# Expert loop of the MoE phase: earlier token lists and row fetches for coming experts, with the pair one-hot in a different scratch area

A Trainium2 kernel in Tile, reviewed for correctness before it was run.

## The reference

~~~python
import math
import jax, jax.numpy as jnp
from jax import lax
import numpy as np
D_MODEL = 1024
BATCH = 1
SEQ = 256
DEPTH = 1
DEC_BATCH = 8
DEC_SEQ = 4
PAST_LEN = 2048
PAGE_SIZE = 128
D_CONV = D_MODEL // 2
CONV_WIDTH = 31
D_SSM = D_MODEL // 2
SSM_GROUP = 16
SSM_GROUPS = D_SSM // SSM_GROUP
SSM_STATE = 64
N_EXPERTS = 32
TOP_K = 4
D_FF = D_MODEL
SWIGLU_LIMIT = 7.0
SWIGLU_ALPHA = 1.702
DT_MIN = 1e-3
DT_MAX = 1e-1
LN_EPS = 1e-5
DN_ALPHA = (2 * DEPTH) ** 0.25
DN_BETA = (8 * DEPTH) ** -0.25
IN_COLS = 2 * D_CONV + D_SSM + 2 * D_MODEL
kernel_name = "gated_conv_s5_moe_decoder_step"
def layer_norm(x, g, b):
    xf = x.astype(jnp.float32)
    mu = jnp.mean(xf, -1, keepdims=True)
    var = jnp.mean(jnp.square(xf - mu), -1, keepdims=True)
    y = (xf - mu) * lax.rsqrt(var + LN_EPS) * g.astype(jnp.float32) + b.astype(jnp.float32)
    return y.astype(x.dtype)
def conformer_conv(z, buf, w_dw, b_dw, ln_g, ln_b, w_pw, b_pw):
    a, gt = jnp.split(z, 2, axis=-1)
    u = a * jax.nn.sigmoid(gt)
    full = jnp.concatenate([buf.astype(u.dtype), u], axis=1)
    v = lax.conv_general_dilated(
        full, w_dw[:, None, :].astype(u.dtype), window_strides=(1,), padding="VALID",
        dimension_numbers=("NWC", "WIO", "NWC"), feature_group_count=D_CONV) + b_dw
    v = jax.nn.silu(layer_norm(v, ln_g, ln_b))
    return v @ w_pw + b_pw, full[:, -(CONV_WIDTH - 1):]
def _scan_combine(e1, e2):
    a1, b1 = e1
    a2, b2 = e2
    return a2 * a1, a2 * b1 + b2
def s5_layer(u, h0_re, h0_im, lam_re, lam_im, log_dt, b_re, b_im, c_re, c_im, d_skip):
    f32 = jnp.float32
    bsz, L, _ = u.shape
    uf = u.astype(f32).reshape(bsz, L, SSM_GROUPS, SSM_GROUP)
    lam = lax.complex(lam_re.astype(f32), lam_im.astype(f32))
    dt = jnp.exp(log_dt.astype(f32))[:, None]
    lam_bar = jnp.exp(lam * dt)
    b_bar = ((lam_bar - 1.0) / lam)[..., None] * lax.complex(b_re.astype(f32), b_im.astype(f32))
    bu = jnp.einsum('blgh,gph->blgp', uf.astype(jnp.complex64), b_bar)
    h0 = lax.complex(h0_re.astype(f32), h0_im.astype(f32))
    bu = bu.at[:, 0].add(lam_bar * h0)
    a = jnp.broadcast_to(lam_bar, bu.shape)
    _, h = lax.associative_scan(_scan_combine, (a, bu), axis=1)
    c = lax.complex(c_re.astype(f32), c_im.astype(f32))
    y = jnp.real(jnp.einsum('blgp,ghp->blgh', h, c)) + d_skip.astype(f32) * uf
    y = y.reshape(bsz, L, D_SSM).astype(u.dtype)
    h_last = h[:, -1]
    return y, jnp.real(h_last).astype(h0_re.dtype), jnp.imag(h_last).astype(h0_im.dtype)
def mixer(h, conv_buf, h0_re, h0_im, p):
    z = h @ p['w_in'] + p['b_in']
    z_conv = z[..., :2 * D_CONV]
    z_ssm = z[..., 2 * D_CONV:2 * D_CONV + D_SSM]
    g_conv = jax.nn.sigmoid(z[..., 2 * D_CONV + D_SSM:2 * D_CONV + D_SSM + D_MODEL])
    g_ssm = jax.nn.sigmoid(z[..., 2 * D_CONV + D_SSM + D_MODEL:])
    conv_out, new_buf = conformer_conv(z_conv, conv_buf, p['w_dw'], p['b_dw'], p['conv_ln_g'],
                                       p['conv_ln_b'], p['w_pw'], p['b_pw'])
    y, new_re, new_im = s5_layer(z_ssm, h0_re, h0_im, p['lam_re'], p['lam_im'], p['log_dt'],
                                 p['b_re'], p['b_im'], p['c_re'], p['c_im'], p['d_skip'])
    yg = jax.nn.gelu(y)
    ssm_out = (yg @ p['w_sv'] + p['b_sv']) * jax.nn.sigmoid(yg @ p['w_sg'] + p['b_sg'])
    merged = g_conv * conv_out + g_ssm * ssm_out
    return merged @ p['w_out'] + p['b_out'], new_buf, new_re, new_im
def moe(h, w_r, b_r, w1, b1, w2, b2):
    shp = h.shape
    t = h.reshape(-1, D_MODEL)
    logits = (t @ w_r + b_r).astype(jnp.float32)
    top_val, top_idx = lax.top_k(logits, TOP_K)
    gates = jax.nn.softmax(top_val, axis=-1)
    comb = jnp.einsum('tk,tke->te', gates,
                      jax.nn.one_hot(top_idx, N_EXPERTS, dtype=jnp.float32)).astype(h.dtype)
    out = jnp.zeros_like(t)
    for e in range(N_EXPERTS):
        gu = t @ w1[e] + b1[e]
        g = jnp.minimum(gu[:, :D_FF], SWIGLU_LIMIT)
        up = jnp.clip(gu[:, D_FF:], -SWIGLU_LIMIT, SWIGLU_LIMIT)
        act = g * jax.nn.sigmoid(SWIGLU_ALPHA * g) * (up + 1.0)
        out = out + comb[:, e:e + 1] * (act @ w2[e] + b2[e])
    return out.reshape(shp)
def block(x, c, conv_buf, h0_re, h0_im, p):
    mod = (jax.nn.silu(c) @ p['w_ada'] + p['b_ada'])[:, None, :]
    sh1, sc1, g1, sh2, sc2, g2 = jnp.split(mod, 6, axis=-1)
    h = x * (1.0 + sc1) + sh1
    m, new_buf, new_re, new_im = mixer(h, conv_buf, h0_re, h0_im, p)
    x = layer_norm(DN_ALPHA * x + g1 * m, p['ln1_g'], p['ln1_b'])
    h = x * (1.0 + sc2) + sh2
    f = moe(h, p['w_router'], p['b_router'], p['w1'], p['b1'], p['w2'], p['b2'])
    x = layer_norm(DN_ALPHA * x + g2 * f, p['ln2_g'], p['ln2_b'])
    return x, new_buf, new_re, new_im
def setup_inputs(seed: int = 0) -> dict:
    key = jax.random.key(seed)
    ks = iter(jax.random.split(key, 64))
    f32 = jnp.float32
    def nrm(shape, scale):
        return scale * jax.random.normal(next(ks), shape, f32)
    L = DEPTH
    G, P, H = SSM_GROUPS, SSM_STATE, SSM_GROUP
    inputs = {
        'x_prompt': nrm((BATCH, SEQ, D_MODEL), 1.0),
        'x_sample': nrm((DEC_BATCH, DEC_SEQ, D_MODEL), 1.0),
        'state_conv': nrm((L, DEC_BATCH, CONV_WIDTH - 1, D_CONV), 1.0),
        'state_ssm_re': nrm((L, DEC_BATCH, G, P), 1.0),
        'state_ssm_im': nrm((L, DEC_BATCH, G, P), 1.0),
        'c_prompt': nrm((BATCH, D_MODEL), 1.0),
        'c_sample': nrm((DEC_BATCH, D_MODEL), 1.0),
        'w_ada': nrm((L, D_MODEL, 6 * D_MODEL), 0.5 * D_MODEL ** -0.5),
        'b_ada': nrm((L, 6 * D_MODEL), 0.02),
        'w_in': nrm((L, D_MODEL, IN_COLS), D_MODEL ** -0.5),
        'b_in': nrm((L, IN_COLS), 0.02),
        'w_dw': nrm((L, CONV_WIDTH, D_CONV), CONV_WIDTH ** -0.5),
        'b_dw': nrm((L, D_CONV), 0.02),
        'conv_ln_g': 1.0 + nrm((L, D_CONV), 0.02),
        'conv_ln_b': nrm((L, D_CONV), 0.02),
        'w_pw': nrm((L, D_CONV, D_MODEL), D_CONV ** -0.5),
        'b_pw': nrm((L, D_MODEL), 0.02),
        'lam_re': -0.5 + nrm((L, G, P), 0.01),
        'lam_im': jnp.broadcast_to(jnp.pi * jnp.arange(P, dtype=f32), (L, G, P)) + nrm((L, G, P), 0.01),
        'log_dt': jax.random.uniform(next(ks), (L, G), f32, math.log(DT_MIN), math.log(DT_MAX)),
        'b_re': nrm((L, G, P, H), (2.0 * H) ** -0.5),
        'b_im': nrm((L, G, P, H), (2.0 * H) ** -0.5),
        'c_re': nrm((L, G, H, P), (2.0 * P) ** -0.5),
        'c_im': nrm((L, G, H, P), (2.0 * P) ** -0.5),
        'd_skip': nrm((L, G, H), 1.0),
        'w_sv': nrm((L, D_SSM, D_MODEL), D_SSM ** -0.5),
        'b_sv': nrm((L, D_MODEL), 0.02),
        'w_sg': nrm((L, D_SSM, D_MODEL), D_SSM ** -0.5),
        'b_sg': nrm((L, D_MODEL), 0.02),
        'w_out': nrm((L, D_MODEL, D_MODEL), DN_BETA * D_MODEL ** -0.5),
        'b_out': nrm((L, D_MODEL), 0.02),
        'ln1_g': 1.0 + nrm((L, D_MODEL), 0.02),
        'ln1_b': nrm((L, D_MODEL), 0.02),
        'w_router': nrm((L, D_MODEL, N_EXPERTS), D_MODEL ** -0.5),
        'b_router': nrm((L, N_EXPERTS), 0.01),
        'w1': nrm((L, N_EXPERTS, D_MODEL, 2 * D_FF), D_MODEL ** -0.5),
        'b1': nrm((L, N_EXPERTS, 2 * D_FF), 0.02),
        'w2': nrm((L, N_EXPERTS, D_FF, D_MODEL), DN_BETA * D_FF ** -0.5),
        'b2': nrm((L, N_EXPERTS, D_MODEL), 0.02),
        'ln2_g': 1.0 + nrm((L, D_MODEL), 0.02),
        'ln2_b': nrm((L, D_MODEL), 0.02),
    }
    return inputs
def reference(x_prompt, x_sample, state_conv, state_ssm_re, state_ssm_im, c_prompt, c_sample,
              w_ada, b_ada, w_in, b_in, w_dw, b_dw, conv_ln_g, conv_ln_b, w_pw, b_pw,
              lam_re, lam_im, log_dt, b_re, b_im, c_re, c_im, d_skip,
              w_sv, b_sv, w_sg, b_sg, w_out, b_out, ln1_g, ln1_b,
              w_router, b_router, w1, b1, w2, b2, ln2_g, ln2_b):
    xp, xs = x_prompt, x_sample
    conv_p, re_p, im_p, conv_s, re_s, im_s = [], [], [], [], [], []
    for l in range(DEPTH):
        p = {
            'w_ada': w_ada[l], 'b_ada': b_ada[l], 'w_in': w_in[l], 'b_in': b_in[l],
            'w_dw': w_dw[l], 'b_dw': b_dw[l], 'conv_ln_g': conv_ln_g[l], 'conv_ln_b': conv_ln_b[l],
            'w_pw': w_pw[l], 'b_pw': b_pw[l], 'lam_re': lam_re[l], 'lam_im': lam_im[l],
            'log_dt': log_dt[l], 'b_re': b_re[l], 'b_im': b_im[l], 'c_re': c_re[l], 'c_im': c_im[l],
            'd_skip': d_skip[l], 'w_sv': w_sv[l], 'b_sv': b_sv[l], 'w_sg': w_sg[l], 'b_sg': b_sg[l],
            'w_out': w_out[l], 'b_out': b_out[l], 'ln1_g': ln1_g[l], 'ln1_b': ln1_b[l],
            'w_router': w_router[l], 'b_router': b_router[l], 'w1': w1[l], 'b1': b1[l],
            'w2': w2[l], 'b2': b2[l], 'ln2_g': ln2_g[l], 'ln2_b': ln2_b[l],
        }
        zbuf = jnp.zeros((xp.shape[0], CONV_WIDTH - 1, D_CONV), xp.dtype)
        zre = jnp.zeros((xp.shape[0], SSM_GROUPS, SSM_STATE), state_ssm_re.dtype)
        xp, nb, nr, ni = block(xp, c_prompt, zbuf, zre, zre, p)
        conv_p.append(nb.astype(state_conv.dtype)); re_p.append(nr); im_p.append(ni)
        xs, nb, nr, ni = block(xs, c_sample, state_conv[l], state_ssm_re[l], state_ssm_im[l], p)
        conv_s.append(nb.astype(state_conv.dtype)); re_s.append(nr); im_s.append(ni)
    return (xp, xs, jnp.stack(conv_p), jnp.stack(re_p), jnp.stack(im_p),
            jnp.stack(conv_s), jnp.stack(re_s), jnp.stack(im_s))
_first_inputs = setup_inputs
def setup_inputs(seed=0):
    import zlib
    import numpy as np
    out = dict(_first_inputs(seed))
    spreads = {}
    factors = {'b_dw': 8.0,
     'conv_ln_g': 117.641,
     'conv_ln_b': 123.512,
     'b_pw': 31.976,
     'lam_re': 74.976,
     'b_sv': 113.859,
     'w_sg': 10.86,
     'b_sg': 200.0,
     'b_out': 24.894,
     'b_router': 24.693,
     'b1': 26.25,
     'b2': 8.0,
     'ln2_g': 20.103,
     'ln2_b': 19.127,
     'c_re': 4.919,
     'c_im': 6.829,
     'd_skip': 3.037,
     'w_sv': 3.021}
    for name, (base, spread) in spreads.items():
        noise = np.random.default_rng([zlib.crc32(name.encode()), seed]).standard_normal(out[name].shape)
        drawn = base * np.exp(spread * noise) if base else spread * noise
        out[name] = __import__('jax').numpy.asarray(drawn.astype(out[name].dtype))
    for name, factor in factors.items():
        out[name] = (out[name] * factor).astype(out[name].dtype)
    return out
_narrow_inputs = setup_inputs
def setup_inputs(seed=0):
    out = dict(_narrow_inputs(seed))
    wider = {'conv_ln_g': 3.06,
     'b_pw': 7.18,
     'lam_re': 4.11,
     'b_sg': 3.86,
     'b_out': 3.04,
     'ln2_g': 3.06,
     'ln2_b': 3.05}
    for name, times in wider.items():
        mean = out[name].mean()
        out[name] = (mean + times * (out[name] - mean)).astype(out[name].dtype)
    return out
_drawn_inputs = setup_inputs
def setup_inputs(seed=0):
    import zlib
    import numpy as np
    out = dict(_drawn_inputs(seed))
    spreads = {}
    factors = {'conv_ln_b': 2.782}
    for name, (base, spread) in spreads.items():
        noise = np.random.default_rng([zlib.crc32(name.encode()), seed]).standard_normal(out[name].shape)
        drawn = base * np.exp(spread * noise) if base else spread * noise
        out[name] = __import__('jax').numpy.asarray(drawn.astype(out[name].dtype))
    for name, factor in factors.items():
        out[name] = (out[name] * factor).astype(out[name].dtype)
    return out
~~~

## The kernel before

This version passed the check below.

Parts that the change does not touch are left out, as marked.

~~~python
import concourse.bass as bass
from concourse import mybir
F32 = mybir.dt.float32
I32 = mybir.dt.int32
U32 = mybir.dt.uint32
BF16 = mybir.dt.bfloat16
F32R = mybir.dt.float32r
AF = mybir.ActivationFunctionType
ALU = mybir.AluOpType
PSUM = bass.MemoryType.PSUM
P = 128
LEAD, KEEP = 2, 4
ON = {"B00": "V", "B01": "V", "B20": "V", "B21": "V", "B31": "V", "C10": "V", "C11": "V", "C20": "V", "C21": "V", "C30":
      "V", "C31": "V", "C40": "V", "C41": "V", "H2": "G", "L11": "V", "M0": "G", "M1": "G", "M2": "G", "R00": "V", "R01": "G",
      "R11": "G", "R21": "G", "R31": "G", "T00": "V", "T01": "A", "T02": "V", "T03": "A", "T10": "V", "T11": "A", "T20": "V",
      "T21": "A", "T30": "V", "T32": "V", "U01": "A", "U02": "V", "U03": "V", "U11": "A", "U12": "V", "U22": "V", "U23": "V",
      "U30": "G", "U32": "V", "W0": "V", "W2": "V", "W4": "V", "a0": "G", "a2": "G", "b01": "V", "b02": "V", "b03": "V", "b11":
      "V", "b20": "V", "b21": "V", "b22": "V", "b23": "V", "b30": "G", "b32": "G", "b33": "V", "g2": "G", "l2": "G", "l5": "G",
      "l6": "G", "m5": "V", "m7": "V", "n31": "G", "n33": "G", "n51": "G", "o0": "V", "o2": "V", "o3": "V", "o6": "V", "o7": "V",
      "p2": "G", "p6": "G", "pw4": "V", "q10": "G", "q11": "G", "q12": "G", "q15": "G", "q2": "G", "q5": "G", "q9": "G", "s1":
      "G", "sg2": "G", "sv0": "G", "x0": "V", "x1": "V", "x2": "V", "x3": "V", "y00": "A", "y10": "A", "y12": "A", "y21": "V",
      "y22": "A", "y31": "V", "z0": "V", "z1": "V", "z2": "V", "z3": "V", "z4": "V", "z6": "V"}
ORDER = """C3 w0 C2 C0 W0 C1 s0 s1 w1 W1 s2 w2 W2 s3 U0 g0 U1 U3 U2 w3 m t C4 a0 D3 W3 S0 r m D1 S1 S2 L0 D1 R0 L1 R1 m m g1 R2 a1 T m
# ... lines 24 to 27 left out
MED = {"hh0": 0, "mg0": 0, "hh1": 1, "mg1": 1, "cb": 2, "mgh0": 2, "cs": 3, "mgh1": 3, "bb": 4, "H0": 4, "ge": 4, "sq": 4,
       "vh": 4, "xsq0": 4, "H1": 5, "yh": 5, "xa0": 5, "zs": 6, "rs": 6, "xa1": 6, "U": 7, "sv2": 7,
       "xsq1": 7, "b1m": 2, "v": 8, "hm0": 8, "scr": 7, "r4": 9, "yx": 9, "hm1": 9}
SBUF = 212 * 1024 - 4352
MAGIC = 12582912.0
TWO_PI = 6.283185
ALPHA = 2.0 ** 0.25
EPS = 1e-5
ENG = mybir.EngineType
NE = 32
NB = 9
TAIL = 0
NONE = 512
class Mem:
    def __init__(self, nc, size):
        nc.alloc_sbuf_tensor("sbuf", (P, size // 4), F32, side="right")
# ... lines 44 to 47 left out
class Region:
# ... lines 49 to 55 left out
    def reserve(self, tag, size, bufs=1):
        if tag not in self.tags:
            self.tags[tag] = [self.take(size) for _ in range(bufs)]
        return self.tags[tag]
# ... lines 60 to 66 left out
class Slots:
    def __init__(self, mem, offs, words):
        self.mem, self.ready, self.words, self.held = mem, list(offs), words, {}
    def get(self, name, at=0):
        assert self.ready and name not in self.held, (name, list(self.held))
        self.held[name] = self.ready.pop(self.ready.index(at) if at else 0)
        return self.view(name, name)
# ... lines 74 to 77 left out
def front(tc, A, O, cst, wr, mo, ms, fp, pm, hp, hl, h2, h2d, cm, posm, cnt, modd, rsc, b1h):
# ... lines 79 to 82 left out
    def psum(name, bufs=4, tag="mm"):
        return pm.tile([P, 512], F32, tag=tag, bufs=bufs, name=name)
    def tr(name):
        return psum(name, 3, "tr")
    def small(shape, name, dt=F32, r=fp):
        return r.tile(shape, dt, name)
# ... lines 89 to 100 left out
    def h512(name):
        return fp.tile([P, 512], F32, tag="sg", bufs=2, name=name)
# ... lines 103 to 110 left out
    def wsplit(name, x, half, k, e):
        hi = fp.tile([P, 1024], F32, tag="hi", bufs=3, name=f"{name}h{half}")
# ... lines 113 to 115 left out
    def mm3(out, w, x, ks=None, late=False):
        n = len(w)
        for k in ks or range(n):
            (wh, wl), (xh, xl) = ([a.bitcast(F32R) for a in p] for p in (w[k], x[k]))
            nc.tensor.matmul(out, wh, xh, start=k == 0, stop=False)
            nc.tensor.matmul(out, wh, xl, start=False, stop=False)
            if not late:
                nc.tensor.matmul(out, wl, xh, start=False, stop=k == n - 1)
        for k in range(n) if late else ():
# ... lines 125 to 130 left out
    V = nc.vector
# ... lines 132 to 245 left out
    Q = [slot("Qre").rearrange("p (a s c) -> p a s c", a=16, s=4),
# ... lines 247 to 257 left out
    G = ((slice(0, 64), slice(0, 16)), (slice(64, 128), slice(16, 32)))
# ... lines 259 to 280 left out
    H = [med(f"H{i}", (16, 73)) for i in range(2)]
# ... lines 282 to 284 left out
    W = [slot(f"W{i}").rearrange("p (a q) -> p a q", a=16) for i in range(2)]
# ... lines 286 to 315 left out
    def weights():
        for nm in ORDER:
# ... lines 318 to 323 left out
            elif s == "q":
                yield nm, "w_in", 6 + j // 2, j % 2, 8
            elif s == "o" and j % 2 == 0:
                for n in ("sg", "sv"):
                    yield f"{n}{j}", f"w_{n}", j // 4, j // 2 % 2, 4
            elif s == "p" and j in (0, 2, 4, 6):
                yield f"pw{j}", "w_pw", j // 4, j // 2 % 2, 4
        for j in range(8):
            yield f"o{j}", "w_out", j // 2, j % 2, 8
    loads, nw, seen, md_n = [], 0, set(), 0
    for nm in ORDER:
        if nm == "m" and md_n % 9 < 8:
            loads.append((nw, 1, "w_ada", 8 + md_n // 9 * 8 + md_n % 9))
        md_n += nm == "m"
# ... lines 338 to 340 left out
    for i, (nm, n, b, *_) in enumerate(halves):
        if (n, b) not in seen:
            seen.add((n, b))
            loads.append((i - LEAD, 0, n, b))
# ... lines 345 to 347 left out
    def pump(n=None, b=None):
        while loads and (len(wr.ready) > KEEP or n and (n, b) not in loaded):
            m, i = loads.pop(0)
            t = loaded[m, i] = slot(f"{m}{i}")
            nc.sync.dma_start(t, A[m][i] if m != "w_ada" else A[m][0, i % 8 * P:(i % 8 + 1) * P, i // 8 * 2048:(i // 8 + 1) * 2048])
        return loaded.get((n, b))
    ws, todo, half = {}, iter(halves), {}
    def ahead(n=1):
        for _ in range(n):
            x = next(todo, None)
# ... lines 358 to 369 left out
    for k in range(10):
        if k < 8:
# ... lines 372 to 375 left out
            else:
                e.tensor_scalar(x, x, md0[:, 8 + k, 0:1], md0[:, k, 0:1], op0=ALU.mult, op1=ALU.add)
        if k % 2 and k > 2:
            n = (k - 3) // 2
            split(hp[n], hh[n // 2][:, n % 2 * 2:n % 2 * 2 + 2], hl[n], on(f"M{n}"))
# ... lines 381 to 396 left out
    def proj(nm, x=hx, ps=None, ks=None):
        ps = ps or psum(f"z{nm}")
        h, l, _ = ws[nm]
        mm3(ps[:, 0:288], [(h[:, k], l[:, k]) for k in range(8)], x, ks, nm == "s0")
        if not ks or 7 in ks:
            used(nm)
        return ps[:, 0:288]
    ahead(3)
    cb = med("cb", (4, 286))
    cs = med("cs", (4, 8, 34))
# ... lines 407 to 412 left out
    U = med("U", (16, 72))
    X = {}
    def st_s(j):
        ps = proj(f"s{j}")
        nc.scalar.activation(zs[:, j], ps, AF.Identity, bias=vcol("b_in", 8 + j))
        ahead()
    def st_w(n):
        X[f"w{n}"] = [w_tr(i, tr(f"tW{i}")) for i in (2 * n, 2 * n + 1)]
# ... lines 421 to 435 left out
    def st_g(j):
        pg = proj(f"g{j}")
        X["sg"] = h512(f"sgl{j}")[:, 0:288]
        nc.scalar.activation(X["sg"], pg, AF.Sigmoid, bias=vcol("b_in", 4 + j))
        ahead()
    def st_a(j):
        pa, sg = proj(f"a{j}"), X["sg"]
        V.scalar_tensor_tensor(cb[:, j, 30:286], pa[:, 0:256], vcol("b_in", j), sg[:, 0:256], op0=ALU.add, op1=ALU.mult)
        V.scalar_tensor_tensor(cs[:, j, :, 30:34], pa[:, 256:288].rearrange("p (s i) -> p s i", i=4), vcol("b_in", j),
                               sg[:, 256:288].rearrange("p (s i) -> p s i", i=4), op0=ALU.add, op1=ALU.mult)
        ahead()
    def st_e(_):
        g.dma_start(O["conv_s"], cs[:, :, :, 4:34])
        g.dma_start(O["conv_p"], cb[:, :, 256:286])
    v = []
    def vt_(j):
        if not v:
            v.append(med("v"))
        return v[0][:, j, 0:256] if isinstance(j, int) else v[0][:, j, 0:256]
# ... lines 455 to 460 left out
    def conv1(j, n):
        for k in range(31):
            t = fp.tile([P, n, 256], F32, tag="tap", bufs=2, name=f"tap{k}") if k else vt_(slice(j, j + n))
# ... lines 464 to 489 left out
    def gt(j):
        j = (j + 8) % 16
        if j // 6 not in gts:
            gts[j // 6] = slot(f"gt{j // 6}")
        return gts[j // 6][:, (j % 6) * 288:(j % 6) * 288 + 288]
    def st_q(j):
        ps = proj(f"q{j}")
        nc.scalar.activation(gt(j), ps, AF.Sigmoid, bias=vcol("b_in", 12 + j))
        ahead()
        X["gates"] = X.get("gates", 0) + 1
        if X["gates"] == 16:
# ... lines 501 to 504 left out
    def st_S(n):
# ... lines 506 to 511 left out
        S = []
        for i in range(2):
            ps = psum(f"S{a0}_{i}")
            for a in range(na):
                nc.tensor.matmul(ps[:, a * 72:a * 72 + 72], W[i][:, a0 + a], U[:, a0 + a], start=True, stop=True)
            S.append(ps[:, 0:na * 72].rearrange("p (a n) -> p a n", a=na))
        sl = slice(a0, a0 + na)
# ... lines 519 to 584 left out
    def st_T(_):
        ps, T, dg = psum("T"), X["T"], X["dg"]
        pv = ps.rearrange("p (j q) -> p j q", j=4)
        for j in range(4):
            for n in range(5):
                for r in range(4):
# ... lines 591 to 594 left out
                    elif n == 2:
                        nc.tensor.matmul(o[:, 0:32], ident[0:32, 0:32], dg[:, a], start=False, stop=True, **pos)
                    else:
                        nc.tensor.matmul(o[:, 32:P], bq[:, n - 3, a], clt[n - 3][:, a, 0:3].rearrange("p k c -> p (k c)"),
# ... lines 599 to 603 left out
    def st_y(r):
# ... lines 605 to 607 left out
        for j in range(4):
            a = 4 * j + r
            nc.tensor.matmul(ps[:, j], X["T"][:, a], U[:, a], start=True, stop=False)
            for i in range(2):
                nc.tensor.matmul(ps[:, j], clt[i][:, a].rearrange("p k c -> p (k c)"), H[i][:, a, 0:72], start=False, stop=i == 1)
# ... lines 613 to 637 left out
    def proj4(nm, j, x):
# ... lines 639 to 642 left out
        if j % 2:
            used(f"{nm}{j - 1}")
            ahead()
        return ps[:, 0:288]
    def mg(j):
# ... lines 648 to 704 left out
    M = (P, P, 32)
# ... lines 706 to 714 left out
    def st_I(_):
# ... lines 716 to 723 left out
        X["h2b"] = fp.tile([P, 2, 1024], F32, "h2b", "tab")
# ... lines 725 to 727 left out
    def st_h(i):
        m = M[i + 1]
        for h in range(2):
            ps = psum(f"h2b{i}_{h}")
            for k in range(4):
                nc.tensor.matmul(ps[0:m, k * P:k * P + P], X["bb"][i][:, 4 * h + k], ident, start=True, stop=True)
            nc.scalar.copy(X["h2b"][0:m, i, 512 * h:512 * h + 512], ps[0:m])
        ps = psum(f"lgb{i}")
# ... lines 736 to 820 left out
    for j in range(8):
        ps = first[j][:, 0:288] if j < 3 else proj(f"o{j}", mp)
        ahead()
        xj = xa[j // 4][:, j % 4]
        V.scalar_tensor_tensor(xj[:, 0:256], ps[:, 0:256], g1c[:, j, 0:1], xj[:, 0:256], op0=ALU.mult, op1=ALU.add)
        ts = late.tile([P, 8, 4], F32, tag="ts", bufs=2, name=f"ts{j}")
# ... lines 827 to 858 left out
    for i, r in enumerate((cst["pm32"][:, 0:1], cst["pm32"])):
        for t in range(3):
            nc.tensor.matmul(ps[0:M[t], 96 + t:97 + t] if i == 0 else ps[0:M[t], 32 * t:32 * t + 32], ev[i][:, t * P:t * P + M[t]], r,
                             start=True, stop=True)
    nc.scalar.activation(rsc[:, 0:2], ps[:, 96:98], AF.Sqrt, bias=cst["eps"])
    nc.scalar.activation(rsc[0:32, 2:3], ps[0:32, 98:99], AF.Sqrt, bias=cst["eps"][0:32])
# ... lines 865 to 896 left out
    to_rows(0, 1)
    nc.tensor.matmul(ps, tri, msk, start=True, stop=False)
    nc.tensor.matmul(ps[:, 1:3], ones[:, 0:1].to_broadcast([P, P]), msk[:, 0:1].to_broadcast([P, 2, 32]), start=False, stop=False)
    nc.tensor.matmul(ps[:, 2], ones[:, 0:1].to_broadcast([P, P]), msk[:, 1], start=False, stop=True)
    V.tensor_copy(cnt[32:33], ps[32:33, 2])
    V.scalar_tensor_tensor(posm, ps, 1.0, msk, op0=ALU.add, op1=ALU.mult)
# ... lines 903 to 920 left out
def moe(tc, sb, wring, pm, ident, iotaj, h2, h2d, h2off, cm, posm, cnt, b1s3, sel, place, acc, accs, w1, w2, tail, pre, ln_rows, first, final):
# ... lines 922 to 926 left out
    def bank(tag, name):
        return pm.tile([P, 512], F32, tag=tag, bufs=1, name=name)
    o_ac, o_g1, o_sg, o_ht, o_yp, o_y1, o_g, o_gst, o_ac2, o_atx, o_tab = (
        place[n] for n in ("acts", "g1", "sg", "ht", "ysp", "y1", "G", "gst", "acts2", "atx", "tab"))
    acts = [at_(o + 1024 * j, [P, 256], f"acts{2 * i + j}") for i, o in enumerate((o_ac, o_ac2, o_ac2 + 2048)) for j in range(2)]
    ats = [at_(o + 1024 * j, [P, 256], f"at{2 * i + j}") for i, o in enumerate((o_sg, o_atx)) for j in range(2)]
    gs, gsx = (at_(h2off + 4096 * i, [P, 1024], f"gs{i}") for i in range(2))
    ht, htx = at_(o_ht, [P, 8, P], "ht"), at_(h2off + 8192, [P, 8, P], "htx")
    tabs = [(t[:, 0:2], t[:, 2:3].bitcast(U32)) for t in (at_(o_tab + 32 * i, [P, 3], f"tab{i}") for i in range(5))]
    ysp = at_(o_yp, [P, 1024], "ysp")
    ysx = at_(o_y1, [P, 1024], "ysx")
    wt = {}
    b1v = b1s3.rearrange("p (u c n) -> p u c n", u=2, c=4)
    todo = [(e, i) for e in range(NE) for i in range(12)]
    at = (NE - 1) * 12 + TAIL
    todo[at:at] = [(NE, i) for i in range(len(tail))]
    def load(n):
        for e, i in todo[:n]:
            t = wring.get(f"w_{e}_{i}").rearrange("p (h d) -> p h d", h=2)
            if e == NE:
                tail[i](t)
            elif i < 8:
# ... lines 949 to 953 left out
    def done(e, ks):
        wring.free(*(f"w_{e}_{k}" for k in ks))
        load(len(ks))
    def onehot(e, lo=None, o=o_g):
        s = at_(o, [P, 3, P], f"S_{e}_{lo}")
        if lo is None:
# ... lines 960 to 966 left out
    def lists(e, s, tab, pair):
        nm, n = f"_{e}_{pair}", 4 if pair else 2
        (tf, ti), ps = tab, pm.tile([P, 512], F32, tag="m", bufs=2, name=f"li_{e}_{pair}")
# ... lines 970 to 973 left out
        for i in range(2) if pair else ():
            nc.vector.tensor_copy(tf[64 * i:64 * i + 64, 1:2], ps[64 * i:64 * i + 64, 2 * i:2 * i + 1])
        if not pair:
            nc.vector.tensor_copy(tf[:, 1:2], ps[:, 0:1])
    def fetch(g, tab):
        nc.gpsimd.indirect_dma_start(out=g, out_offset=None, in_=h2d, in_offset=bass.IndirectOffsetOnAxis(ap=tab[1], axis=0),
                                     bounds_check=287, oob_is_err=False)
    def columns(nm, gs=gs):
        for h in range(2):
            tp = pm.tile([P, 4, P], F32, tag="m", bufs=2, name=f"gt{nm}_{h}")
            for i in range(4):
                nc.tensor.transpose(tp[:, i], gs[:, P * (4 * h + i):P * (4 * h + i) + P], ident)
            (nc.vector.tensor_copy if h else nc.scalar.copy)(ht[:, 4 * h:4 * h + 4], tp)
    def columns_x(nm, m):
        r = slice(64 * m, 64 * m + 64)
        tp = pm.tile([P, 8, 64], F32, tag="m", bufs=2, name=f"gt{nm}")
# ... lines 990 to 1000 left out
    def ff1_mm(e, h, w, outs, fill={}):
        for c, (o, tp) in enumerate(outs):
            nc.tensor.matmul(o, sel[0:96, e:e + 1].to_broadcast([96, w]), b1v[0:96, :, c, :], start=True, stop=False, tile_position=tp)
        for k in range(8):
            if k in fill:
# ... lines 1006 to 1009 left out
    def ff1(e, b, fill={}):
        gu = bank("ABC"[b and 1 + b % 2], f"gu_{e}_{b}")
        outs = [(gu[32 * c:32 * c + 32, :].rearrange("p (u n) -> p u n", u=2), (0, 32 * c)) for c in range(4)]
        h = htx[:, :, 32 * b - 64:32 * b - 32] if b > 1 else ht[:, :, 64 * (e % 2) + 32 * b:64 * (e % 2) + 32 * b + 32]
# ... lines 1014 to 1017 left out
        for m, (a, t) in enumerate(bs):
            for h in range(2):
                o = 256 * m + 128 * h
                nc.tensor.transpose(tp[:, o:o + P], a[:, h * P:h * P + P], ident)
        for m, (a, t) in enumerate(bs):
            nc.scalar.copy(t, tp[:, 256 * m:256 * m + 256])
    def ff2(e, b, ys, r, fill={}):
        y = bank("CBA"[b and 1 + b % 2], f"y_{e}_{b}")
        at = ats[b if b < 2 else 2 + b % 2]
        for kt in range(8):
            if kt in fill:
                fill[kt]()
            c, h = kt // 2, kt % 2
            for q in range(4):
                nc.tensor.matmul(y[32 * q:32 * q + 32, 0:256], at[:, h * P + 32 * c:h * P + 32 * c + 32],
                                 wt[e][8 + c][:, h, 256 * q:256 * q + 256], start=kt == 0, stop=kt == 7, tile_position=(0, 32 * q))
        for q in range(4):
            i, s = slice(32 * q, 32 * q + 32), slice(256 * q, 256 * q + 256)
            if e + 1 == NE and b < 2:
                nc.vector.tensor_tensor(wt[NE][0][r:r + 32, 0, s], y[i, 0:256], wt[NE][1][i, 0, s], op=ALU.mult)
            (nc.vector.tensor_copy if q % 2 and b else nc.scalar.copy)(ys[r:r + 32, s], y[i, 0:256])
    def gates(o, nm, tab):
        g = at_(o, [P, 288], f"gst{nm}")
        nc.vector.tensor_scalar(g, iotaj[:, 0:288], tab[0][:, 0:1], tab[0][:, 1:2], op0=ALU.is_equal, op1=ALU.mult)
        return g
    def scatter(nm, gst, ys, gated=False):
        for t in range(2):
            for n in range(2):
                sc = pm.tile([P, 512], F32, tag="sc", bufs=2, name=f"sc{nm}_{t}_{n}")
                nc.tensor.matmul(sc, gst[:, t * P:t * P + P], ys[:, n * 512:n * 512 + 512], start=True, stop=True)
                a = acc[:, t, n * 512:n * 512 + 512]
                if gated:
                    u = at_(o_g1, [P, 512], f"u{nm}_{t}_{n}")
                    nc.vector.tensor_tensor(u, sc, wt[NE][1][:, 0, n * 512:n * 512 + 512], op=ALU.mult)
                    sc = u
                nc.vector.tensor_tensor(a, a, sc, op=ALU.add)
        ss = pm.tile([P, 512], F32, tag="sc", bufs=2, name=f"ss{nm}")
        for c in range(4):
            nc.tensor.matmul(ss[32 * c:32 * c + 32, 0:256], gst[:, 256:288], ys[:, c * 256:c * 256 + 256],
                             start=True, stop=True, tile_position=(0, 32 * c))
        ss = ss[:, 0:256]
        if gated:
            u = at_(o_atx, [P, 256], f"us{nm}")
            nc.vector.tensor_tensor(u, ss, wt[NE][1][:, 1, 256:512], op=ALU.mult)
            ss = u
        nc.vector.tensor_tensor(accs, accs, ss, op=ALU.add)
    def more(e, reg):
        nm, tab = f"_{e}_m", tabs[4]
        lists(e, onehot(e, 192), tab, 0)
        fetch(gsx, tab)
        def part(m):
            columns_x(f"{nm}{m}", m)
            gu = [bank("BC"[i], f"gu{nm}{m}_{i}") for i in range(2)]
            ff1_mm(e, htx[:, :, 64 * m:64 * m + 64], 64,
                   [(gu[c // 2][64 * (c % 2):64 * (c % 2) + 64, :].rearrange("p (u n) -> p u n", u=2), (0, 64 * (c % 2))) for c in range(4)])
            for i in range(2):
                silu(f"{nm}{m}_{i}", ats[2 + i], gu[i], i)
            act_tr(f"{nm}{m}", list(zip(ats[2:], ats[:2])))
            y = bank("B", f"y{nm}{m}")
            for kt in range(8):
                c, h = kt // 2, kt % 2
                for q in range(2):
                    nc.tensor.matmul(y[64 * q:64 * q + 64, :], ats[c // 2][:, h * P + 64 * (c % 2):h * P + 64 * (c % 2) + 64],
                                     wt[e][8 + c][:, h, 512 * q:512 * q + 512], start=kt == 0, stop=kt == 7, tile_position=(0, 64 * q))
            for q in range(2):
                nc.scalar.copy(ysx[64 * m:64 * m + 64, 512 * q:512 * q + 512], y[64 * q:64 * q + 64, :])
        part(0)
        with tc.If(reg > 256):
            part(1)
        scatter(nm, gates(o_atx, nm, tab), ysx, e + 1 == NE)
    def hint(e, reg, half, b):
        tc.mark_branch_hint_location(f"{half}{e}_{b}", hint=reg > 32 * b, engines=engs)
    def tokens(e):
        reg = nc.values_load(cnt[32:33, e:e + 1], engines=with_pool, min_val=0, max_val=288)
        hint(e, reg, "a", 1)
        return reg
    def rest(e, reg, half, f, b=1):
        with tc.If(reg > 32 * b, label=f"{half}{e}_{b}"):
            if b < 5:
                hint(e, reg, half, b + 1)
            end = f(b)
            if b < 5:
                rest(e, reg, half, f, b + 1)
            if end:
                end()
    def ph1(e, reg):
        def f(b):
            if b in (2, 4):
                columns_x(f"_{e}_{b}", b // 2 - 1)
            ff1(e, b)
            if b == 5:
                with tc.If(reg > 192):
                    more(e, reg)
        rest(e, reg, "a", f)
        hint(e, reg, "b", 1)
        ff1(e, 0, {5: lambda: act_tr(f"_{e}_1", [(acts[1], ats[1])])})
    def ph2(e, reg):
        def f(b):
            end, fill = None, {}
            if b == 2:
                nm = f"_{e}_x"
                gst = gates(o_g, nm, tabs[2 + e % 2])
                def end():
                    scatter(nm, gst, ysx, e + 1 >= NE)
            if b < 5:
                fill[4] = lambda: act_tr(f"_{e}_{b + 1}", [(acts[b + 1], ats[2 + (b + 1) % 2])])
            ff2(e, b, *((ysp, 64 * (e % 2) + 32) if b == 1 else (ysx, 32 * b - 64)), fill)
            return end
        rest(e, reg, "b", f)
        return None if e + 1 == NE else tokens(e + 1)
    steps = pre()
    load(len(wring.ready))
    def step(n=1):
        for _ in range(n):
            if "xa" in wring.held and next(steps, 0) == 0:
                load(1)
    with tc.manual_schedule(engines={ENG.PE, ENG.DVE, ENG.Activation, ENG.Pool}):
        s, sx = onehot(0, o=o_sg), onehot(0, 64)
        reg = tokens(0)
        for h in range(2):
            g = pm.tile([P, 512], F32, tag="m", bufs=2, name=f"ga{h}")
            for t in range(3):
                nc.tensor.matmul(g, s[:, t], h2[:, t, 512 * h:512 * h + 512], start=t == 0, stop=t == 2)
            (nc.vector.tensor_copy if h else nc.scalar.copy)(acc[:, 0, 512 * h:512 * h + 512], g)
        columns("_0", acc[:, 0])
        lists(0, s, tabs[0], 1)
        lists(0, sx, tabs[2], 0)
        for t in (accs, ysp[0:64], ysx, *acts[1:], acc, gsx, gs):
            nc.gpsimd.memset(t, 0.0)
        fetch(gsx, tabs[2])
        for e in range(NE):
            last, j = e + 1 == NE, e // 2
            if not last:
                s = onehot(e + 1, 64)
            ph1(e, reg)
            done(e, range(8))
            if e % 2 == 0 and e:
                scatter(f"_{e}", gst, ysp)
            if not last:
                lists(e + 1, s, tabs[2 + (e + 1) % 2], 0)
                fetch(gsx, tabs[2 + (e + 1) % 2])
            reg = ph2(e, reg)
            if e:
                step()
            if e == 1 or e and e % 2 == 0:
                gst = gates(o_gst, f"_{e}", tabs[j % 2])
            if e % 2 == 0 and e + 2 < NE:
                lists(e + 2, onehot(e + 2), tabs[(j + 1) % 2], 1)
                fetch(gs, tabs[(j + 1) % 2])
            if e == NE - 2:
                x, g = wt[NE]
                for t in range(2):
                    nc.gpsimd.tensor_tensor(acc[:, t], acc[:, t], g[:, 0], op=ALU.mult)
                    nc.gpsimd.tensor_tensor(acc[:, t], acc[:, t], x[:, t], op=ALU.add)
                nc.gpsimd.tensor_tensor(accs, accs, g[:, 1, 256:512], op=ALU.mult)
                nc.gpsimd.tensor_tensor(accs, accs, g[:, 1, 0:256], op=ALU.add)
            if last:
                nc.gpsimd.tensor_tensor(wt[NE][0][0:64, 0], ysp[0:64], wt[NE][1][0:64, 0], op=ALU.mult)
                ln_rows()
            act_tr(f"_{e}", [(acts[0], ats[0])])
            if last:
                nc.scalar.activation(at_(o_g, [P, 1], "sqrt"), ident[:, 0:1], AF.Sqrt)
                p1 = first("")
            elif e % 2:
                columns(f"_{e + 1}")
            ff2(e, 0, ysp, 64 * (e % 2))
            done(e, range(8, 12))
            if last:
                final("", p1, gst, wt[NE][0][:, 0], ysp, wt[NE][1])
            if e == 0:
                step(3)
                nc.gpsimd.memset(ysp[64:128], 0.0)
def kernel_body(tc, A, O, ring):
    nc = tc.nc
    mem = Mem(nc, SBUF)
    cp = Region(mem, 0, 33 * 1024 + 512)
    with tc.tile_pool(name="dram", bufs=1, space=bass.MemoryType.DRAM) as dr:
        cc = cp.tile([P, 480], F32, name="consts")
        nc.scalar.dma_start(cc, A["params"][:, 0:480])
        ones = cp.tile([P, 4], F32, name="ones")
        nc.vector.memset(ones, 1.0)
        eps = cp.tile([P, 1], F32, name="eps")
        nc.vector.memset(eps, EPS)
        cst = {"ident": cc[:, 0:128], "iota": cc[:, 128:448], "pm32": cc[:, 448:480], "ones": ones, "eps": eps, "lga": cp.tile([P, 16], F32, name="lga")}
        o = cp.take(12288)
        hp, hl = ([mem.at(o + 2304 * i, [P, 2, 288], F32, f"{n}{i}") for i in range(4)] for n in ("hp", "hl"))
        h2off = o
        h2 = mem.at(h2off, [P, 3, 1024], F32, "h2")
        cm = cp.tile([P, 3, 32, 2], F32, name="cm")
        comb = cm[:, :, :, 0]
        posm = cp.tile([P, 3, 32], F32, name="posm")
        cnt = cp.tile([P, 32], I32, name="cnt")
        sel = cp.tile([P, 32], BF16, name="sel")
        nc.vector.tensor_copy(sel, cc[:, 448:480])
        rsc = cp.tile([P, 3], F32, name="rsc")
        b1h = cp.tile([P, 2048], BF16, name="b1h")
        h2d = dr.tile([288, 1024], F32, name="h2d")
        modd = dr.tile([9, 1024], F32, name="modd")
        x1d = dr.tile([256, 1024], F32, name="x1d")
        xsd = dr.tile([P, 256], F32, name="xsd")
        wr = Slots(mem, [cp.take(0) + 8192 * i for i in range(ring)], 2048)
        o = cp.lo + 8192 * ring
        fp, sb = Region(mem, o, SBUF), Region(mem, o, SBUF)
        mo = [fp.take(4672) for _ in range(4)]
        fp.reserve("hi", 4096, 3)
        fp.reserve("tap", 2048, 2)
        m6 = [fp.take(4672) for _ in range(6)]
        mo += [m6[i] for i in (0, 4, 5, 1, 2, 3)]
        fp.reserve("tab", 8192)
        ms = Slots(mem, mo, 1168)
        with tc.tile_pool(name="fps", bufs=1, space=PSUM) as pm:
            with tc.manual_schedule(engines={ENG.PE, ENG.DVE, ENG.Activation, ENG.Pool}):
                xa, lga = front(tc, A, O, cst, wr, mo, ms, fp, pm, hp, hl, h2, h2d, cm, posm, cnt, modd, rsc, b1h)
        with tc.tile_pool(name="mps", bufs=1, space=PSUM) as pm:
            place = {}
            def put(end, **sizes):
                for n, size in sizes.items():
                    place[n] = sb.take(size)
                assert sb.lo <= end, (sb.lo, end)
                sb.lo = end
            wr.ready += [sb.take(8192) for _ in range((m6[4] - sb.lo) // 8192)]
            put(m6[4], acts=2048, accs=1024, G=1536)
            wr.ready.append(sb.take(8192))
            wr.get("xa", m6[4])
            put(m6[5] + 4672, gst=1152)
            put(SBUF, acts2=4096, atx=2048, acc=8192, ysp=4096, y1=4096, g1=2048, ht=4096, sg=2048, tab=160)
            acc = mem.at(place["acc"], [P, 2, 1024], F32, "acc")
            accs = mem.at(place["accs"], [P, 256], F32, "accs")
            b2s = mem.at(place["ysp"], [96, 1024], F32, "b2")[64:96]
            nc.gpsimd.dma_start(b2s, A["b2"][0])
            ident = cst["ident"]
            def pre():
                ps = pm.tile([P, 512], F32, tag="m", bufs=2, name="cbt")
                for t in range(3):
                    nc.tensor.transpose(ps[0:32, t * P:t * P + P], comb[:, t, :], ident)
                cbt = mem.at(place["sg"], [96, 288], F32, "cbts")[64:96]
                nc.scalar.copy(cbt, ps[0:32, 0:288])
                for t in range(2):
                    for n in range(2):
                        ps = pm.tile([P, 512], F32, tag="sc", bufs=2, name=f"b2_{t}_{n}")
                        nc.tensor.matmul(ps, cbt[:, t * P:t * P + P], b2s[:, n * 512:n * 512 + 512], start=True, stop=True)
                        a = acc[:, t, n * 512:n * 512 + 512]
                        nc.vector.tensor_tensor(a, a, ps, op=ALU.add)
                ps = pm.tile([P, 512], F32, tag="sc", bufs=2, name="b2_s")
                for c in range(4):
                    nc.tensor.matmul(ps[32 * c:32 * c + 32, 0:256], cbt[:, 256:288], b2s[:, c * 256:c * 256 + 256],
                                     start=True, stop=True, tile_position=(64, 32 * c))
                nc.vector.tensor_tensor(accs, accs, ps[:, 0:256], op=ALU.add)
                yield
                ps = pm.tile([P, 512], F32, tag="sc", bufs=2, name="rsb")
                dg = mem.at(place["G"], [P, 3, P], F32, "dg")
                for t in range(3):
                    m = P if t < 2 else 32
                    nc.vector.tensor_scalar(dg[0:m, t, 0:m], ident[0:m, 0:m], rsc[0:m, t:t + 1], None, op0=ALU.mult)
                    nc.tensor.matmul(ps[:, t * P:t * P + m], ones[0:m, 0:1].to_broadcast([m, P]), dg[0:m, t, 0:m], start=True, stop=True)
                for j in range(8):
                    x = xa[j // 4][:, j % 4]
                    nc.vector.tensor_tensor(x, x, ps[:, 0:288], op=ALU.mult)
                    nc.gpsimd.tensor_scalar(x, x, lga[:, j:j + 1], lga[:, 8 + j:9 + j], op0=ALU.mult, op1=ALU.add)
                yield
                ys = mem.at(place["acts2"], [P, 1024], F32, "x1s")
                for t in range(2):
                    for h in range(2):
                        ps = pm.tile([P, 512], F32, tag="m", bufs=2, name=f"tx{t}_{h}")
                        for i in range(4):
                            nc.tensor.transpose(ps[:, i * P:i * P + P], xa[h][:, i, t * P:t * P + P], ident)
                        nc.scalar.copy(ys[:, 512 * h:512 * h + 512], ps)
                    nc.scalar.dma_start(x1d[t * P:t * P + P], ys)
                    if t:
                        break
                    ps = pm.tile([P, 512], F32, tag="m", bufs=2, name="txs")
                    xs = mem.at(place["G"], [P, 256], F32, "x1ss")
                    for j in range(8):
                        c, i = j // 2, j % 2
                        nc.tensor.matmul(ps[32 * c:32 * c + 32, i * P:i * P + P], xa[j // 4][:, j % 4, 256:288], ident,
                                         start=True, stop=True, tile_position=(0, 32 * c))
                    nc.scalar.copy(xs, ps[:, 0:256])
                    nc.scalar.dma_start(xsd, xs)
                    yield
# ... lines 1297 to 1309 left out
            H = [slice(0, 512), slice(512, 1024)]
# ... lines 1311 to 1313 left out
            def psum(name, tag):
                return pm.tile([P, 512], F32, tag=tag, bufs=1 + (len(tag) > 1), name=name)
            def first(nm):
                p1 = [psum(f"s1{h}{nm}", "AB"[h]) for h in range(2)]
                for h in range(2):
                    nc.tensor.matmul(p1[h], ident, acc[:, 1, H[h]], start=True, stop=False)
                return p1
            def final(nm, p1, gst, ysg, ys, g):
                V = nc.vector
# ... lines 1323 to 1326 left out
                u = mem.at(place["g1"], [P, 256], F32, "ul")
                def share(t, h, ps, first=True):
                    nc.tensor.matmul(ps, gst[:, t * P:t * P + P], ysg[:, H[h]], start=first, stop=True)
                def rstd(mv, var):
                    nc.scalar.activation(mv[:, 2:3], var, AF.Sqrt, bias=eps)
                    return lambda: V.reciprocal(mv[:, 2:3], mv[:, 2:3])
                def norm(out, s, mv, gg, bb):
                    V.scalar_tensor_tensor(out, s, mv[:, 0:1], gg, op0=ALU.subtract, op1=ALU.mult)
                    V.scalar_tensor_tensor(out, out, mv[:, 2:3], bb, op0=ALU.mult, op1=ALU.add)
                def norm_p(out, s, mv, gg, bb, first=True):
                    if first:
                        V.tensor_scalar(mv[:, 3:4], mv[:, 0:1], mv[:, 2:3], -1.0, op0=ALU.mult, op1=ALU.mult)
# ... lines 1339 to 1345 left out
                for c in range(4):
                    nc.tensor.matmul(ss[32 * c:32 * c + 32, 0:256], gst[:, 256:288], ys[:, c * 256:c * 256 + 256],
                                     start=True, stop=True, tile_position=(0, 32 * c))
                for h in range(2):
                    share(1, h, p1[h], False)
# ... lines 1351 to 1364 left out
                mm = psum(f"fm{nm}", "sc")
                nc.tensor.matmul(mm[:, 0:1], m4, sq[:, 8:9], start=True, stop=True)
                V.bn_stats(sts[1][:, 0], p1[0])
                mv = mvs[2]
# ... lines 1369 to 1374 left out
                mm = psum(f"fv{nm}", "sc")
                nc.tensor.matmul(mm[:, 0:1], m4, sq[:, 11:12], start=True, stop=True)
                r1()
                r2 = rstd(mv, mm[:, 0:1])
# ... lines 1379 to 1387 left out
_RAW = ['x_prompt', 'x_sample', 'w_ada', 'w_router', 'b_router',
        'w1', 'b1', 'w2', 'b2', 'ln2_g', 'ln2_b']
_OUT = [('y_prompt', (1, 256, 1024)), ('y_sample', (128, 256)), ('states', (128, 2, 16, 9)),
        ('conv_s', (128, 4, 8, 30)), ('conv_p', (128, 4, 30))]
_RING = 12
def _layout(I):
# ... lines 1394 to 1403 left out
    parts = [np.eye(128), np.broadcast_to(np.arange(320), (128, 320)), np.tile(np.eye(32), (4, 1)),
             np.triu(np.ones((128, 128)), 1),
             c.T.reshape(8, 128, 9).transpose(1, 0, 2).reshape(128, 72),
             gp(I['lam_re'][0]), gp(I['lam_im'][0]), gp(np.repeat(I['log_dt'][0], 64)), np.tile(I['d_skip'][0].reshape(16, 32).T, (4, 1))]
# ... lines 1408 to 1415 left out
    L = {n: I[n] for n in _RAW}
# ... lines 1417 to 1431 left out
def kernel(**inputs):
# ... lines 1433 to 1438 left out
    for name, a in _layout({n: np.asarray(v) for n, v in inputs.items()}).items():
        arrays[f"in_{name}_dram"] = a
        A[name] = nc.dram_tensor(f"in_{name}_dram", a.shape, mybir.dt.from_np(a.dtype), kind="ExternalInput").ap()
    for name, shape in _OUT:
        O[name] = nc.dram_tensor(f"out_{name}_dram", shape, F32, kind="ExternalOutput").ap()
# ... lines 1444 to 1448 left out
~~~

## The change

The change takes token-list building off the critical path of the expert loop. The pair one-hot for experts e+3 and e+4 is built at the end of each odd trip in the idle `ysx` bytes. Its list and its gather into `gs` are issued at the top of the next even trip, so the gather overlaps both expert phases. The list for the next expert's overflow tokens also moves ahead of `ph1`, right after its one-hot.

~~~diff
--- before.py
+++ after.py
@@ -1144,27 +1144,32 @@
         lists(0, sx, tabs[2], 0)
         for t in (accs, ysp[0:64], ysx, *acts[1:], acc, gsx, gs):
             nc.gpsimd.memset(t, 0.0)
         fetch(gsx, tabs[2])
+        ahead, sp = True, onehot(2, o=o_y1)
         for e in range(NE):
             last, j = e + 1 == NE, e // 2
             if not last:
                 s = onehot(e + 1, 64)
+            if ahead:
+                lists(e + 2, sp, tabs[(j + 1) % 2], 1)
+                fetch(gs, tabs[(j + 1) % 2])
+            if not last:
+                lists(e + 1, s, tabs[2 + (e + 1) % 2], 0)
             ph1(e, reg)
             done(e, range(8))
             if e % 2 == 0 and e:
                 scatter(f"_{e}", gst, ysp)
             if not last:
-                lists(e + 1, s, tabs[2 + (e + 1) % 2], 0)
                 fetch(gsx, tabs[2 + (e + 1) % 2])
             reg = ph2(e, reg)
             if e:
                 step()
             if e == 1 or e and e % 2 == 0:
                 gst = gates(o_gst, f"_{e}", tabs[j % 2])
-            if e % 2 == 0 and e + 2 < NE:
-                lists(e + 2, onehot(e + 2), tabs[(j + 1) % 2], 1)
-                fetch(gs, tabs[(j + 1) % 2])
+            ahead = e % 2 and e + 3 < NE
+            if ahead:
+                sp = onehot(e + 3, o=o_y1)
             if e == NE - 2:
                 x, g = wt[NE]
                 for t in range(2):
                     nc.gpsimd.tensor_tensor(acc[:, t], acc[:, t], g[:, 0], op=ALU.mult)
~~~

## The check

The check is the build for the chip, then a run in the instruction-level simulator with its race detector on. The run must end, and the outputs must be finite and agree with the reference within bounds. The ways it can end:

A. it passes
B. a data race: two accesses to the same memory (SBUF, PSUM or DRAM) that nothing orders, a PSUM bank conflict among them
C. a semaphore race: a wait that different increments can meet, or an increment or clear that is not ordered with a wait and can change what the wait sees
D. deadlock or hang: instructions wait on each other for ever, whether the build finds the cycle, the simulator stops, or the run times out
E. NaN or inf turns up in an output or on the way
F. wrong values: finite, but they differ from the reference by more than the check allows
G. a read of memory that was never written or still holds another tile's data, or an access out of bounds
H. the build refuses the kernel: no space, an operand or instruction that the hardware rules do not allow, or a check of the builder such as low-precision accumulation
I. the chip stops the program with an error

## The review, before the run

**Scratch at `o_y1` (the least trusted place).** `sp` is `[P, 3, P]` fp32, 1536 bytes per partition, laid over `ysx` (4096 bytes).
- `ysx` is written by `ff2` for b >= 2 inside `ph2`, and by `more` inside `ph1`. It is read by `scatter(nm, gst, ysx, ...)` in `end()` and by the scatter in `more`.
- `sp = onehot(e + 3, o=o_y1)` comes after `ph2(e, reg)` has returned, so that expert's scatter has been issued.
- `lists(e + 2, sp, ...)` comes at the top of the next trip, before `ph1`, so `more` and `ff2` write `ysx` only afterwards.
- Between the two stand `act_tr`, `columns`, `ff2(e, 0, ysp, ...)`, `done` and `onehot(e + 1, 64)` at `o_g`. None of them touches `y1`. `step()` runs before `sp` is built on odd trips, and its visible parts use `sg`, `G` and `acts2`.
- The order across the `If` needs PE reads in the block to precede a later write of the same bytes. The old code had this pattern at `o_g`: the gates are read by the scatter in the `If`, then `onehot(e + 2)` overwrites them. Tile derives both orders.

**Leftover one-hot values in `ysx`.** The scatter contracts over all 128 rows, but a short expert rewrites only some 32-row blocks. The other rows may now hold 0 or 1 in columns 0 to 383. `gates` multiplies by `tab[0][:, 1:2]`, which is zero for an empty row, so the product is 0 times a finite value. Before the loop, `ysx` is cleared first and `sp` is written next, so nothing there is unwritten. Reading older contents through another view has a precedent: `acts[2]` to `acts[5]` share bytes with `x1s` and may be transposed without a fresh write.

**Trip counts.**
- `ahead` is True before e=0. Afterwards it is true only for odd e with e+3 < 32, that is 1, 3, ..., 27.
- Lists are therefore made at e = 0, 2, ..., 28 for pairs 2, 4, ..., 30, the same set as under `e % 2 == 0 and e + 2 < NE`.
- The one-hot index agrees: e+3 at odd e is e+2 one trip later.

**Pair tables.**
- At e=2, `lists(4)` writes `tabs[0]`. Its last reader, `gates` for pair 0, ran at e=1.
- At e=4, `lists(6)` writes `tabs[1]`. Its last reader was `gates` at e=2.
- At e=28, pair 30 goes to `tabs[1]`, and e=30 reads `tabs[15 % 2]`. No table is overwritten early.

**`gs`.** `columns("_2")` reads it at the end of e=1. The next `fetch(gs, ...)` comes at the top of e=2, in program order after those transposes. The first fetch follows the clearing of `gs`, and `h2d` is already read by the earlier `fetch(gsx, tabs[2])`.

**Moved `lists(e + 1, s, ...)`.** It writes `tabs[2 + (e + 1) % 2]`, last read in `ph2(e - 1)`. `ph2(e)` uses the other parity and `more` uses `tabs[4]`. The move also reads `s` before `more` can overwrite `o_g` with `onehot(e, 192)`. `fetch(gsx, ...)` stays after `ph1`, whose `columns_x` still needs the old rows.

**PSUM.** The lists still use tag "m" with two buffers, one bank each, drained by copies into the table. The extra lists before `ph1` only shift the rotation. Tile orders reuse, so two engines do not meet in a bank.

**Deadlock.** The four manually ordered engines follow one program order: one-hot, PE list, table copies, Pool fetch. Each wait points backwards, so no cycle forms.

**Build and numerics.** 1536 bytes fit in 4096. One-hot names do not repeat, and no operand type, partition start or matmul shape is new. The arithmetic is unchanged.

The remaining doubt is dependency tracking for the new alias across conditional blocks, and hidden users of `y1`. The visible order leaves no window for one.

A 88%, B 4%, C 1%, D 1%, E 1%, F 2%, G 2%, H 1%, I 0%.

Forecast: A

## The result

The version read memory that it had not written, or went out of bounds.

~~~text
RuntimeError: Attempt to read data for sbuf tensor ysx.369_2965 (id: 375) accessed memory that's potentially conflicting with
  - S_8_None.613_8681 (line 47, 
~~~

## The repair

A later version passed the same check. Against the failing version:

~~~diff
--- before.py
+++ after.py
@@ -1139,19 +1139,19 @@
             for t in range(3):
                 nc.tensor.matmul(g, s[:, t], h2[:, t, 512 * h:512 * h + 512], start=t == 0, stop=t == 2)
             (nc.vector.tensor_copy if h else nc.scalar.copy)(acc[:, 0, 512 * h:512 * h + 512], g)
         columns("_0", acc[:, 0])
         lists(0, s, tabs[0], 1)
         lists(0, sx, tabs[2], 0)
         for t in (accs, ysp[0:64], ysx, *acts[1:], acc, gsx, gs):
             nc.gpsimd.memset(t, 0.0)
         fetch(gsx, tabs[2])
-        ahead, sp = True, onehot(2, o=o_y1)
+        ahead, sp = True, onehot(2, o=o_g1)
         for e in range(NE):
             last, j = e + 1 == NE, e // 2
             if not last:
                 s = onehot(e + 1, 64)
             if ahead:
                 lists(e + 2, sp, tabs[(j + 1) % 2], 1)
                 fetch(gs, tabs[(j + 1) % 2])
             if not last:
                 lists(e + 1, s, tabs[2 + (e + 1) % 2], 0)
@@ -1162,19 +1162,19 @@
             if not last:
                 fetch(gsx, tabs[2 + (e + 1) % 2])
             reg = ph2(e, reg)
             if e:
                 step()
             if e == 1 or e and e % 2 == 0:
                 gst = gates(o_gst, f"_{e}", tabs[j % 2])
             ahead = e % 2 and e + 3 < NE
             if ahead:
-                sp = onehot(e + 3, o=o_y1)
+                sp = onehot(e + 3, o=o_g1)
             if e == NE - 2:
                 x, g = wt[NE]
                 for t in range(2):
                     nc.gpsimd.tensor_tensor(acc[:, t], acc[:, t], g[:, 0], op=ALU.mult)
                     nc.gpsimd.tensor_tensor(acc[:, t], acc[:, t], x[:, t], op=ALU.add)
                 nc.gpsimd.tensor_tensor(accs, accs, g[:, 1, 256:512], op=ALU.mult)
                 nc.gpsimd.tensor_tensor(accs, accs, g[:, 1, 0:256], op=ALU.add)
             if last:
                 nc.gpsimd.tensor_tensor(wt[NE][0][0:64, 0], ysp[0:64], wt[NE][1][0:64, 0], op=ALU.mult)
~~~

## Which parts matter

Each of these was run through the same check:

- only the part of the repair at lines 1148 to 1148 (from `ahead, sp = True, onehot(2, o=o_y1)`) of the failing version: read memory that it had not written, or went out of bounds, as before
- only the part of the repair at lines 1171 to 1171 (from `sp = onehot(e + 3, o=o_y1)`) of the failing version: read memory that it had not written, or went out of bounds, as before

## Why

**The fault.** `sp = onehot(e + 3, o=o_y1)` and the initial `onehot(2, o=o_y1)` place a `[P, 3, P]` fp32 tile over `ysx`. `ysx` is placed once, cleared once before the loop, and then rewritten by each expert in no more rows than its token count calls for. Its readers take all 128 partitions.

**Bytes.** The one-hot is 3 × 128 × 4 = 1536 bytes per partition, which is columns 0 to 383 of `ysx`. The pre-loop matmul reads `s[:, t]` for all three t at full width, so the tile is taken to cover every partition.

**Writers of `ysx`.** In `ph2`, `ff2` writes rows `32 * b - 64` onwards, 32 at a time, and only when `reg > 32 * b`.
- b = 2 fills rows 0–31 and needs a count above 64.
- b = 5 fills rows 96–127 and needs a count above 160.

In `more`, `part(0)` writes rows 0–63, and `part(1)` writes the rest only above 256.

**Readers.** `scatter` uses `ys[:, n * 512:n * 512 + 512]`, so n = 0 reads columns 0–511 on all partitions. An expert with more than 64 but at most 160 tokens leaves at least rows 96–127 as they were. So does `more` for rows 64–127 with a count from 193 to 256.

**Order of events.** `S_8_None` is the name from `onehot(8)`, and e + 3 = 8 gives trip e = 5. It overwrites the one-hots for 2, 4 and 6 at the same address. `onehot(10)` replaces it at the end of trip 7, after `ph2`. The refused read of `ysx` therefore points to trip 6 or 7: a `scatter` reached rows that the current expert had not rewritten and that still belonged to the one-hot.

The code issues these steps in order and the check reported no race. The reader meets bytes last written through another tile. That the message names `S_8_None`, not the one-hot for 2, fits a check on what actually executed. If so, in trips 0 to 5 these reads were skipped or the rows had been rewritten since the latest one-hot.

In the earlier version no visible line put another tile over `ysx` during the loop. Rows left over from a previous expert were still `ysx` data.

**The repair.** Both changed lines move the one-hot to `o_g1`, which holds 2048 bytes. It is built before the loop or after `ph2`, and consumed by `lists(e + 2, sp, ...)` before `ph1`. The visible users of `g1`, the `u` tile in a gated `scatter` and `ul` in `final`, come in the last trip, while `ahead` is false from trip 29 on. `u` is written in full before it is read.

Both lines are needed, as the partial runs show.
- With only line 1148 repaired, the one-hots for 4, 6, 8 and later still land in `ysx`.
- With only line 1171 repaired, the one-hot for 2 is written after the clearing and stays in each row until an expert rewrites it.

This removes the foreign bytes rather than hiding them. The moved `lists` and the earlier `fetch(gs, ...)` stay in the passing version, so they are not the cause.

**Not settled.** The message is cut off. It does not show which `scatter` read, which of the two trips, or the token counts. Clearing `ysx` again after each `lists(e + 2, sp, ...)` might also serve; not run.

## On a chip

Probably only the checker objects: the leftover values are finite zeros and ones, and `gates` multiplies by `tab[0][:, 1:2]`, which should be zero for a row without a token. The code already relied on that for rows left over from earlier experts. This rests on the code, with parts of `onehot` and `lists` left out, and no chip run is shown.

## The review in hindsight

The review found the right bytes and the right mechanism: "The other rows may now hold 0 or 1 in columns 0 to 383." It then closed the point with "so the product is 0 times a finite value" and "nothing there is unwritten". That settles numerics and NaN, but not whether the simulator lets `ysx` read bytes last written as another tile.

The unchecked step was "Reading older contents through another view has a precedent: `acts[2]` to `acts[5]` share bytes with `x1s` and may be transposed without a fresh write." The lines that follow the loop with the `x1s` stores are left out and no token counts are shown, so whether `acts` is cleared there, or whether such a transpose ever ran, was not known. It could not serve as a precedent.

The printed code held a nearer case. `b2s` borrows rows 64–95 of `ysp`, and after `step(3)` at e = 0 the code runs `nc.gpsimd.memset(ysp[64:128], 0.0)`, which gives the rows back to `ysp`. `ysx` has no such line after `sp`, only the clearing before the loop. Setting the rows written by `ff2` at `32 * b - 64` beside the full-height read in `scatter` would have made G the main risk instead of 2%.

The checks on trip counts, tables and the moved `lists` agree with the repaired version, which keeps those lines and passes.

## What to carry to other kernels

When a scratch tile is laid over a long-lived buffer, compare the rows each trip rewrites with the rows each reader takes. If the reader takes more, clear or rewrite the borrowed bytes through the buffer before the read, or place the scratch elsewhere. Correct order and a zero weight do not satisfy a simulator that tracks which tile last wrote each byte. Move every placement, the one before the loop included: here each of the two alone still failed.
